# A change to a kernel

A Trainium2 kernel in Tile. Each change is traced through the code before it is run; then its result is given, and at the end why.

## The reference

~~~python
import numpy as np
def setup_inputs():
    batch, dim = 1024, 4096
    return {
        "x": np.random.randn(batch, dim).astype(np.float32),
        "y": np.random.randn(batch, dim).astype(np.float32),
        "axis": -1,
    }
def reference(x: np.ndarray, y: np.ndarray, axis: int) -> np.ndarray:
    return np.sum(np.abs(x - y), axis=axis).astype(np.float32)
import numpy as _np_drawn
_drawn = setup_inputs
def setup_inputs():
    _np_drawn.random.seed(254050287)
    return _drawn()
~~~

## The kernel

This version passes the check below.

~~~python
from contextlib import ExitStack
import concourse.bass as bass
import concourse.tile as tile
from concourse import mybir
from concourse._compat import with_exitstack
F32 = mybir.dt.float32
ABS = mybir.ActivationFunctionType.Abs
AX = mybir.AxisListType.X
F32 = mybir.dt.float32
ABS = mybir.ActivationFunctionType.Abs
AX = mybir.AxisListType.X
PIECES = [1728, 1024, 640, 384, 320]
HALVES = [2048, 2048]
class Entry:
    def __init__(self, nc):
        self.nc = nc
        self.rest = []
        hook = nc.inst_callbacks[-1]
        here = nc.cur_bb.bb.name
        done = []
        def closing(ins):
            if done or nc.cur_bb.bb.name == here or ins.engine != mybir.EngineType.Pool:
                return
            mine = [x.opcode for x in nc.cur_bb.bb.instructions if x.engine == mybir.EngineType.SP]
            if mine.count("EventSemaphore") < 2:
                return
            done.append(ins)
            for x in self.rest:
                nc.cur_bb.bb.instructions.append(x)
        nc.remove_inst_callback(hook)
        nc.push_inst_callback(closing)
        nc.push_inst_callback(hook)
    def put(self, emit, before=None):
        nc = self.nc
        hook = nc.inst_callbacks[-1]
        lower = nc._always_lower_symbolic_ap
        nc.remove_inst_callback(hook)
        nc._always_lower_symbolic_ap = False
        n = len(nc.cur_bb.bb.instructions)
        try:
            emit()
        finally:
            nc._always_lower_symbolic_ap = lower
            nc.push_inst_callback(hook)
        here = nc.cur_bb.bb.instructions
        main = nc.main_func.blocks[0].instructions
        while len(here) > n:
            mine = here.pop(n)
            if before is None:
                self.rest.append(mine)
            else:
                first = next(i for i, x in enumerate(main) if x.engine == mine.engine and x.opcode == before)
                main.insert(first, mine)
@with_exitstack
def kernel_body(ctx, tc, x, y, axis, out):
    nc = tc.nc
    P = nc.NUM_PARTITIONS
    R, C = x.shape
    K = R // P
    xr = x.rearrange("(p k) c -> p k c", p=P, k=K)
    yr = y.rearrange("(p k) c -> p k c", p=P, k=K)
    orr = out.rearrange("(p k) -> p k", p=P, k=K)
    assert sum(PIECES) == C and sum(HALVES) == C
    n_part = len(PIECES) - 1
    n2 = len(HALVES)
    H = K // 2
    entry = Entry(nc)
    put = entry.put
    def sbuf(name, shape):
        return nc.alloc_sbuf_tensor(name, shape, F32, align_bytes=256).ap()
    xa = sbuf("xa_rows", [P, H, C])
    xb = sbuf("xb_rows", [P, H, C])
    yb = sbuf("yb_rows", [P, H, C])
    ro = sbuf("ro_sums", [P, K])
    half = sbuf("half_sums", [P, 2, n2])
    absd = nc.alloc_psum_tensor("abs_piece", [P, C], F32).ap()
    last = sbuf("last_piece", [P, n_part + PIECES[-1]])
    s_first = nc.alloc_semaphore("s_first")
    s_xb = nc.alloc_semaphore("s_xb")
    s_row = [nc.alloc_semaphore(f"s_row{k}") for k in range(H - 1)]
    s_piece = [nc.alloc_semaphore(f"s_piece{i}") for i in range(len(PIECES))]
    s_sub = nc.alloc_semaphore("s_sub")
    s_act = nc.alloc_semaphore("s_act")
    s_end = nc.alloc_semaphore("s_end")
    s_out = nc.alloc_semaphore("s_out")
    for r in (slice(0, 1), slice(1, H)):
        put(lambda: nc.sync.dma_start(out=xa[:, r, :], in_=xr[:, r, :]).then_inc(s_first, 16), before="Drain")
    put(lambda: nc.scalar.dma_start(out=yb, in_=yr[:, 0:H, :]).then_inc(s_first, 16), before="UnconditionalBranch")
    put(lambda: nc.sync.dma_start(out=xb[:, 0:H - 1, :], in_=xr[:, H:K - 1, :]).then_inc(s_xb, 16))
    for k in range(H - 1):
        put(lambda: nc.sync.wait_ge(s_sub, k + 1))
        put(lambda: nc.sync.dma_start(out=yb[:, k, :], in_=yr[:, H + k, :]).then_inc(s_row[k], 16))
    o = 0
    for i, w in enumerate(PIECES):
        c = slice(o, o + w)
        put(lambda: nc.sync.dma_start(out=xb[:, H - 1, c], in_=xr[:, K - 1, c]).then_inc(s_piece[i], 16))
        if i == 0:
            put(lambda: nc.sync.wait_ge(s_sub, H))
        put(lambda: nc.sync.dma_start(out=yb[:, H - 1, c], in_=yr[:, K - 1, c]).then_inc(s_piece[i], 16))
        o += w
    count = [0, 0]
    def sub(tx, ty, waits):
        for s, v in waits:
            put(lambda: nc.vector.wait_ge(s, v))
        put(lambda: nc.vector.tensor_sub(out=tx, in0=tx, in1=ty).then_inc(s_sub, 1))
        count[0] += 1
    def take_back(waits):
        for s, v in waits:
            put(lambda: nc.vector.wait_ge(s, v).then_inc(s, -v))
    def absum(tx, to, sem, out=None):
        put(lambda: nc.scalar.wait_ge(s_sub, count[0]))
        put(lambda: nc.scalar.activation(tx if out is None else out, tx, ABS, accum_out=to).then_inc(sem, 1))
        count[1] += sem is s_act
    for k in range(H):
        sub(xa[:, k, :], yb[:, k, :], [(s_first, 48)] if k == 0 else [])
        absum(xa[:, k, :], ro[:, k:k + 1], s_act)
    take_back([(s_first, 48)])
    sub(xb[:, 0, :], yb[:, 0, :], [(s_xb, 16), (s_row[0], 16)])
    absum(xb[:, 0, :], ro[:, H:H + 1], s_act)
    take_back([(s_xb, 16), (s_row[0], 16)])
    for k in (1, 2):
        o = 0
        for i, w in enumerate(HALVES):
            c = slice(o, o + w)
            sub(xb[:, k, c], yb[:, k, c], [(s_row[k], 16)] if i == 0 else [])
            absum(xb[:, k, c], half[:, k - 1, i:i + 1], s_act)
            o += w
        take_back([(s_row[k], 16)])
    done56 = count[1]
    o = 0
    for i, w in enumerate(PIECES):
        c = slice(o, o + w)
        tx, ty = xb[:, H - 1, c], yb[:, H - 1, c]
        if i == 2:
            put(lambda: nc.vector.wait_ge(s_act, done56))
            put(lambda: nc.vector.reduce_sum(out=ro[:, K - 3:K - 1], in_=half, axis=AX).then_inc(s_end, 1))
        if i < n_part:
            sub(tx, ty, [(s_piece[i], 32)])
            absum(tx, last[:, i:i + 1], s_end, absd[:, c])
        else:
            put(lambda: nc.vector.wait_ge(s_piece[i], 32))
            put(lambda: nc.vector.tensor_sub(out=last[:, n_part:n_part + w], in0=tx, in1=ty).then_inc(s_end, 1))
            put(lambda: nc.vector.wait_ge(s_end, n_part + 2))
            put(lambda: nc.vector.reduce_sum(out=ro[:, K - 1:K], in_=last, axis=AX, apply_absolute_value=True).then_inc(s_end, 1))
        o += w
    take_back([(s, 32) for s in s_piece] + [(s_act, done56), (s_sub, count[0])])
    done = n_part + 3
    put(lambda: nc.sync.wait_ge(s_end, done))
    put(lambda: nc.sync.dma_start(out=orr, in_=ro).then_inc(s_out, 16))
    put(lambda: nc.sync.wait_ge(s_end, done).then_inc(s_end, -done))
    put(lambda: nc.sync.wait_ge(s_out, 16).then_inc(s_out, -16))
_INS = ['x', 'y', 'axis']
_OUTS = [((1024,), 'float32')]
_NUMBERS = {'axis': -1}
def kernel(**inputs):
    import numpy as _np
    import concourse.bacc as _bacc
    import concourse.tile as _tile
    from concourse import mybir as _mybir
    from concourse.bass_utils import run_bass_kernel_spmd as _run
    nc = _bacc.Bacc("TRN2", target_bir_lowering=False, num_devices=1)
    arrays, args = {}, []
    for name in _INS:
        if name in _NUMBERS:
            args.append(_NUMBERS[name])
            continue
        a = _np.ascontiguousarray(inputs[name])
        if a.dtype.kind in "iu":
            a = a.astype(_np.int64)
        arrays[f"in_{name}_dram"] = a
        args.append(nc.dram_tensor(f"in_{name}_dram", a.shape, _mybir.dt.from_np(a.dtype), kind="ExternalInput").ap())
    for i, (shape, dtype) in enumerate(_OUTS):
        dt = _mybir.dt.from_np(_np.dtype(dtype))
        args.append(nc.dram_tensor(f"out_{i}_dram", shape, dt, kind="ExternalOutput").ap())
    with _tile.TileContext(nc) as tc:
        kernel_body(tc, *args)
    r = _run(nc, [arrays], core_ids=[0])
    got = tuple(r.results[0][f"out_{i}_dram"] for i in range(len(_OUTS)))
    return got[0]
~~~

## The check

Each version is built for the chip and then run in the instruction-level simulator with its race detector on. The run must end, and the outputs must be finite and agree with the reference within bounds. A version can fail by a data race, a semaphore race, a deadlock, NaN or inf, wrong values, a read of memory that it has not written, or a refusal by the build. The simulator fills memory that was never written with NaN and refuses most reads of bytes that still belong to an earlier tile. Tile gives a tile its slot at its first write; tiles of one tag take their slots in the order in which the code first writes them, while other ready work may be reordered; a deadlock over slots is found when the kernel is built. The race detector takes semaphore waits and drains, with what follows from them, as order. Queue order serves between TensorE's matmuls and transposes, except in the row-tile case below; on another engine it does not order a compute instruction's write after an earlier compute instruction's read, whatever the distance. It also counts as data races, when nothing orders them, two engines on one PSUM bank and 32-partition quadrant, reads included; two matmuls from different row tiles of one tiling mode into one bank and quadrant; and two Pool instructions in which different Q7 cores both read or both write the same 16 partitions, the cores being counted from each operand's start partition. A wait on an engine's compute instruction covers its earlier compute instructions. Most reads of SBUF or PSUM bytes last written under another tensor's name are refused, padding included.

## Change 1, to the kernel above

~~~diff
--- before.py
+++ after.py
@@ -10,7 +10,7 @@
 ABS = mybir.ActivationFunctionType.Abs
 AX = mybir.AxisListType.X
 PIECES = [1728, 1024, 640, 384, 320]
-HALVES = [2048, 2048]
+HALF = 2048
 class Entry:
     def __init__(self, nc):
         self.nc = nc
@@ -60,9 +60,8 @@
     xr = x.rearrange("(p k) c -> p k c", p=P, k=K)
     yr = y.rearrange("(p k) c -> p k c", p=P, k=K)
     orr = out.rearrange("(p k) -> p k", p=P, k=K)
-    assert sum(PIECES) == C and sum(HALVES) == C
+    assert sum(PIECES) == C and 2 * HALF == C and PIECES[0] <= HALF and sum(PIECES[1:-1]) <= HALF
     n_part = len(PIECES) - 1
-    n2 = len(HALVES)
     H = K // 2
     entry = Entry(nc)
     put = entry.put
@@ -72,8 +71,8 @@
     xb = sbuf("xb_rows", [P, H, C])
     yb = sbuf("yb_rows", [P, H, C])
     ro = sbuf("ro_sums", [P, K])
-    half = sbuf("half_sums", [P, 2, n2])
-    absd = nc.alloc_psum_tensor("abs_piece", [P, C], F32).ap()
+    half = sbuf("half_sums", [P, K - 1, 2])
+    dif = nc.alloc_psum_tensor("differences", [P, C], F32).ap()
     last = sbuf("last_piece", [P, n_part + PIECES[-1]])
     s_first = nc.alloc_semaphore("s_first")
     s_xb = nc.alloc_semaphore("s_xb")
@@ -88,62 +87,59 @@
     put(lambda: nc.scalar.dma_start(out=yb, in_=yr[:, 0:H, :]).then_inc(s_first, 16), before="UnconditionalBranch")
     put(lambda: nc.sync.dma_start(out=xb[:, 0:H - 1, :], in_=xr[:, H:K - 1, :]).then_inc(s_xb, 16))
     for k in range(H - 1):
-        put(lambda: nc.sync.wait_ge(s_sub, k + 1))
+        put(lambda: nc.sync.wait_ge(s_sub, 2 * (k + 1)))
         put(lambda: nc.sync.dma_start(out=yb[:, k, :], in_=yr[:, H + k, :]).then_inc(s_row[k], 16))
     o = 0
     for i, w in enumerate(PIECES):
         c = slice(o, o + w)
         put(lambda: nc.sync.dma_start(out=xb[:, H - 1, c], in_=xr[:, K - 1, c]).then_inc(s_piece[i], 16))
         if i == 0:
-            put(lambda: nc.sync.wait_ge(s_sub, H))
+            put(lambda: nc.sync.wait_ge(s_sub, 2 * H))
         put(lambda: nc.sync.dma_start(out=yb[:, H - 1, c], in_=yr[:, K - 1, c]).then_inc(s_piece[i], 16))
         o += w
     count = [0, 0]
-    def sub(tx, ty, waits):
+    def sub(tx, ty, c, waits):
         for s, v in waits:
             put(lambda: nc.vector.wait_ge(s, v))
-        put(lambda: nc.vector.tensor_sub(out=tx, in0=tx, in1=ty).then_inc(s_sub, 1))
+        put(lambda: nc.vector.tensor_sub(out=dif[:, c], in0=tx, in1=ty).then_inc(s_sub, 1))
         count[0] += 1
     def take_back(waits):
         for s, v in waits:
             put(lambda: nc.vector.wait_ge(s, v).then_inc(s, -v))
-    def absum(tx, to, sem, out=None):
+    def absum(c, to, sem):
         put(lambda: nc.scalar.wait_ge(s_sub, count[0]))
-        put(lambda: nc.scalar.activation(tx if out is None else out, tx, ABS, accum_out=to).then_inc(sem, 1))
+        put(lambda: nc.scalar.activation(dif[:, c], dif[:, c], ABS, accum_out=to).then_inc(sem, 1))
         count[1] += sem is s_act
-    for k in range(H):
-        sub(xa[:, k, :], yb[:, k, :], [(s_first, 48)] if k == 0 else [])
-        absum(xa[:, k, :], ro[:, k:k + 1], s_act)
-    take_back([(s_first, 48)])
-    sub(xb[:, 0, :], yb[:, 0, :], [(s_xb, 16), (s_row[0], 16)])
-    absum(xb[:, 0, :], ro[:, H:H + 1], s_act)
-    take_back([(s_xb, 16), (s_row[0], 16)])
-    for k in (1, 2):
-        o = 0
-        for i, w in enumerate(HALVES):
-            c = slice(o, o + w)
-            sub(xb[:, k, c], yb[:, k, c], [(s_row[k], 16)] if i == 0 else [])
-            absum(xb[:, k, c], half[:, k - 1, i:i + 1], s_act)
-            o += w
-        take_back([(s_row[k], 16)])
-    done56 = count[1]
-    o = 0
+    for k in range(K - 1):
+        tx = xa[:, k, :] if k < H else xb[:, k - H, :]
+        ty = yb[:, k % H, :]
+        come = [(s_first, 48)] if k == 0 else [(s_xb, 16), (s_row[0], 16)] if k == H else [(s_row[k - H], 16)] if k > H else []
+        for i in range(2):
+            c = slice(i * HALF, (i + 1) * HALF)
+            free = [(s_act, count[1] - 1)] if count[1] > 1 else []
+            sub(tx[:, c], ty[:, c], c, (come if i == 0 else []) + free)
+            absum(c, half[:, k, i:i + 1], s_act)
+        take_back(come)
+    halves = count[1]
+    o, q = 0, 0
     for i, w in enumerate(PIECES):
         c = slice(o, o + w)
         tx, ty = xb[:, H - 1, c], yb[:, H - 1, c]
         if i == 2:
-            put(lambda: nc.vector.wait_ge(s_act, done56))
-            put(lambda: nc.vector.reduce_sum(out=ro[:, K - 3:K - 1], in_=half, axis=AX).then_inc(s_end, 1))
+            put(lambda: nc.vector.reduce_sum(out=ro[:, 0:K - 1], in_=half, axis=AX).then_inc(s_end, 1))
         if i < n_part:
-            sub(tx, ty, [(s_piece[i], 32)])
-            absum(tx, last[:, i:i + 1], s_end, absd[:, c])
+            q = HALF if i == 1 else q
+            d = slice(q, q + w)
+            sub(tx, ty, d, [(s_piece[i], 32)] + ([(s_act, halves - 1 + i)] if i < 2 else []))
+            absum(d, last[:, i:i + 1], s_end)
+            q += w
         else:
             put(lambda: nc.vector.wait_ge(s_piece[i], 32))
             put(lambda: nc.vector.tensor_sub(out=last[:, n_part:n_part + w], in0=tx, in1=ty).then_inc(s_end, 1))
             put(lambda: nc.vector.wait_ge(s_end, n_part + 2))
             put(lambda: nc.vector.reduce_sum(out=ro[:, K - 1:K], in_=last, axis=AX, apply_absolute_value=True).then_inc(s_end, 1))
         o += w
-    take_back([(s, 32) for s in s_piece] + [(s_act, done56), (s_sub, count[0])])
+    take_back([(s, 32) for s in s_piece] + [(s_act, halves), (s_sub, count[0])])
     done = n_part + 3
     put(lambda: nc.sync.wait_ge(s_end, done))
     put(lambda: nc.sync.dma_start(out=orr, in_=ro).then_inc(s_out, 16))
~~~

### Trace

1. The hunks in order.
- `HALVES` becomes `HALF = 2048`; the assert changes; `n2` goes.
- `half` grows to [128, 7, 2]; PSUM `absd` is renamed `dif`, [128, 4096] fp32.
- SP waits on `s_sub` become `2 * (k + 1)` and `2 * H`.
- `sub` writes `dif[:, c]`; `absum` runs Abs in place on `dif[:, c]`.
- One loop over rows 0..6 in two halves, with a `free` wait on `s_act` and `take_back(come)` per row.
- Piece loop: the wait `wait_ge(s_act, done56)` before the `half` reduce is removed; the reduce covers `ro[:, 0:7]`; pieces go to `dif[:, d]`; pieces 0 and 1 wait on `s_act`.
- The final `take_back` uses `halves`.

2. Constants. P=128, K=8, H=4, C=4096, n_part=4. The assert: 1728 ≤ 2048, and 1024+640+384 = 2048 ≤ 2048; it holds. `dif` is 4096×4 B = 16 KiB, all 8 banks, the same size as `absd`. A bank is 512 columns: half 0 is banks 0–3, half 1 is banks 4–7. `half` grows by 40 bytes.

3. Operands. `tensor_sub` has two SBUF inputs and an fp32 PSUM output. The Trainium skill, page "PSUM — Partial Sum Buffer", allows VectorE and ScalarE fp32 reads and writes there. The activation covers 2048 PSUM columns, below the ScalarE limit of 4K for PSUM; `accum_out` is in SBUF. These operands are legal.

4. Row loop. Number the subs j = 2k+i, j = 0..13. Before sub j, `count[1]` = j, so `free` is `(s_act, j-1)` for j ≥ 2. Only ScalarE activations increment `s_act`, so value j−1 means activations 0..j−2 are complete.
- j=0: banks 0–3, waits `s_first` ≥ 48. Activation 0 waits `s_sub` ≥ 1.
- j=1: banks 4–7, no wait; activation 0 may run alongside on banks 0–3.
- j=2: banks 0–3, waits `s_act` ≥ 1, activation 0 done. Activation 1 is on banks 4–7.
- j=8 (k=4): waits `s_xb` 16, `s_row[0]` 16, `s_act` ≥ 7; activation 6, the last on banks 0–3, is done.
- j=13: waits `s_act` ≥ 12, activation 11 done, the last on banks 4–7.
Does activation j overlap a sub on its banks? It waits `s_sub` ≥ j+1, and sub j+2 waits for it. The row loop keeps the engines on different banks.

5. Refill of `yb`. Subs 2k and 2k+1 read `yb[:, k]`; `s_sub` ≥ 2(k+1) means both are complete: 2, 4, 6 for k = 0, 1, 2, and 8 for slot 3 before piece 0's `yb` load. Row k ≥ 4 reads `yb[:, k % 4]` and `xb[:, k-4]` after `s_row[k-4]` ≥ 16; `s_xb` is waited at k=4 on the VectorE queue, ahead of rows 5 and 6. These waits cover the reloads.

6. `take_back(come)`. At k=0 it removes 48 from `s_first` after sub 1; at k=4, 5, 6 it removes 16 from `s_xb` and `s_row[0..2]`. Each has VectorE as sole waiter, and its own wait requires the full count first. No cycle arises: SP needs `s_sub` ≥ 2, 4, 6, 8, all reached by j=7, which needs only `s_first` and `s_act`.

7. Piece placement. `halves` = 14; `count[0]` is 14 on entry.
- i=0: q=0, d=[0,1728), banks 0–3. Waits `s_act` ≥ 13: activation 12 done. Activation 13 is on banks 4–7.
- i=1: q=2048, d=[2048,3072), banks 4–5. Waits `s_act` ≥ 14: activation 13 done. Piece 0's activation is on banks 0–3.
- i=2: d=[3072,3712): 3072/512 = bank 6, 3711/512 = bank 7. No `s_act` wait of its own; the wait ≥ 14 precedes it on the VectorE queue. Piece 1's activation is on banks 4–5, disjoint.
- i=3: d=[3712,4096): 3712/512 = 7.25, bank 7. Waits: `[(s_piece[3], 32)]` only.

8. Is bank 7 shared between piece 2's activation and piece 3's sub? Activation of piece 2 waits `s_sub` ≥ 17, then reads and writes `dif[:, 3072:3712]`; columns 3584–3711 lie in bank 7. Piece 3's `tensor_sub` writes `dif[:, 3712:4096]`, bank 7, all 128 partitions. Piece 2's activation increments `s_end`. The VectorE instructions between sub 16 and sub 17 are only `wait_ge(s_piece[3], 32)`. That semaphore comes from SP DMAs whose last SP wait is `s_sub` ≥ 8, which carries no knowledge of that activation. The first VectorE wait on `s_end` is `wait_ge(s_end, n_part + 2)` at i=4, after sub 17. In the other direction, the activation waits for 17, not 18, so it is not placed after sub 17 either. The same PSUM page states that two engines on one bank and quadrant collide even at disjoint columns, and the check counts that as a data race. In the earlier version only ScalarE touched `absd`, so shared banks between pieces did no harm. ScalarE and VectorE now reach bank 7 with nothing ordering them.

9. The removed `done56` wait. The reduce at i=2 reads `half[:, 0:7, 0:2]`, written by activations 0..13 under that name: all 14 entries, k=0..6, i=0..1. The wait `s_act` ≥ 14 at i=1 stands earlier on the VectorE queue and covers them. `ro[:, 0:7]` is written by this reduce and `ro[:, 7:8]` by the last one.

10. `s_end`. Four piece activations, the `half` reduce and the last sub give 6 = `n_part + 2`; the final reduce gives 7 = `done`. Value 6 needs all six increments, so `last[:, 0:4]` and `last[:, 4:324]` are complete before the reduce. The SP wait for 7 needs every increment.

11. Final `take_back`. `s_act` 14 matches 14 increments. `s_sub` ends at `count[0]` = 14+4 = 18. ScalarE's last wait on `s_sub` (≥ 18) precedes piece 3's activation, which the wait `s_end` ≥ 6 covers. SP's waits precede the piece `yb` loads, covered by `s_piece` ≥ 32. The clears come after their waiters.

12. Values. Each row 0..6 sums two halves of |x−y|; row 7 sums four non-negative partials and 320 absolute differences. The arithmetic matches the reference.

13. Weighing. The build should accept the operands, the semaphore counts balance, and the row loop alternates banks under the `free` wait. The one fault is step 8: piece 2's activation on `dif[:, 3072:3712]` and piece 3's sub on `dif[:, 3712:4096]` share bank 7 in every quadrant, and no wait links them on any schedule. The forecast is a data race, reported as a PSUM bank conflict in the piece loop.

Verdict before the run: it fails with a data race (chance of passing: 4 in 100).

### Result

The version failed with a data race.

~~~text
PsumBankConflict: PSUM bank conflict (core 0): DVE WRITE(differences) and the earlier Activation WRITE(differences) both use PSUM bank 7, partitions 0-31, and nothing orders them: the earlier instruction is Activation instruction #18 and engine DVE is only synchronized with Activation instructions through #15.
Prior Instruction I-154 : ACT Activation wait:S[s_sub]>=17 out=[dt.float32@differences_set+3072:[[4096, 128], [1, 640]], dt.float32@last_piece_set+2:[[324, 128], [1, 1]]] in=[dt.float32@differences_set+3072:[[4096, 128], [1, 640]], 0, 1, 0] func=ActivationFunctionType.Abs  update:S[s_end]++1
Current Instruction I-156 : DVE TensorTensor wait:S[s_piece3]>=32 out=[dt.float32@differences_set+3712:[[4096, 128], [1, 384]]] in=[dt.float32@xb_rows_set+15680:[[16384, 128], [1, 384]], dt.float32@yb_rows_set+15680:[[16384, 128], [1, 384]]] op=AluOpType.subtract  update:S[s_sub]++1
~~~

## Trying a fix

Step 8 found it: I-154 is piece 2's activation on `dif[:, 3072:3712]`, I-156 piece 3's sub on `dif[:, 3712:4096]`, both in bank 7. The sub needs a wait covering that activation; four `s_end` increments precede it, so one added wait keeps the placement.

~~~diff
--- before.py
+++ after.py
@@ -131,5 +131,5 @@
             q = HALF if i == 1 else q
             d = slice(q, q + w)
-            sub(tx, ty, d, [(s_piece[i], 32)] + ([(s_act, halves - 1 + i)] if i < 2 else []))
+            sub(tx, ty, d, [(s_piece[i], 32)] + ([(s_act, halves - 1 + i)] if i < 2 else [(s_end, i + 1)] if i == 3 else []))
             absum(d, last[:, i:i + 1], s_end)
             q += w
~~~

Before piece 3's sub, `s_end` can receive exactly the activations of pieces 0, 1 and 2 and the `half` reduce. The wait for 4 needs them all, so bank 7 is free. Piece 3's activation and the last sub increment only after this wait, which avoids a semaphore race. Totals 6 and 7 stay. The other bank sharings are already ordered; the remaining risk is a hidden fault at the closing semaphore clears, which looks small. Chance of passing: 93 in 100.

The patched version passed the check.

The run confirms that the added wait closes the bank 7 conflict and brings no deadlock or semaphore race; the version was not run on a chip. It cures the fault with no surplus order: the other three increments already come before piece 2's activation. It gives up the overlap of that activation with piece 3's sub. Placing piece 3 in bank 0, after piece 0's activation, might keep it; no run tested that.

## Why change 1 failed

The rule comes from the Trainium skill, page "PSUM — Partial Sum Buffer", and the check applies it too: two engines on one bank and quadrant need an order, even at disjoint columns. In the passing kernel pieces also shared banks of `absd`, but only ScalarE touched it, while the subs stayed in SBUF. By that page a chip would be harmed when the two overlap: `PSUM_COLLISION`, wrong data read, writes dropped; the overlap on a chip is not run.

The trace in hindsight. Step 8 decided it, on the placement worked out in step 7. The result settles that the build accepts the PSUM operands of step 3. The patched version leaves the row loop of step 4 as it was and passes, which supports that step in the simulator only. The trace named no second fault and none showed, and no step rested on left-out lines.

To carry over. When a change makes VectorE write PSUM slices that ScalarE then processes, divide each slice's first and last fp32 column by 512, and for every bank that two slices share in one quadrant, neighbours or not, find the wait that orders the later slice's write after the earlier slice's activation. Between two engines, disjoint columns give no protection inside one bank and quadrant.
